# A change to a kernel

A Trainium2 kernel in raw Bass. Each change is traced through the code before it is run; then its result is given, and at the end why.

## The inputs

From the reference program:

~~~python
D_MODEL = 1024
BATCH = 1
SEQ = 256
DEPTH = 1
DEC_BATCH = 8
DEC_SEQ = 8
PAST_LEN = 2048
PAGE_SIZE = 128
GLA_HEADS = 4
GLA_DK = D_MODEL // 8
GLA_DV = D_MODEL // 4
GLA_KEY = GLA_HEADS * GLA_DK
GLA_VAL = GLA_HEADS * GLA_DV
GATE_RANK = 16
GATE_NORMALIZER = 16.0
GLA_CHUNK = 64
RMS_EPS = 1e-6
POOL_GROUPS = 4
POOL_WIDTH = D_MODEL // 2
POOL_GC = POOL_WIDTH // POOL_GROUPS
POOL_WINDOWS = (2, 4, 8, 16)
POOL_WMAX = 16
POOL_BUF = POOL_WMAX - 1
N_EXPERTS = 32
TOP_K = 4
D_FF = D_MODEL
SWIGLU_LIMIT = 7.0
GLU_ALPHA = 1.702
MOE_BLOCK = 128
LN_EPS = 1e-5
DEEPNORM_ALPHA = (2.0 * DEPTH) ** 0.25
DEEPNORM_BETA = (8.0 * DEPTH) ** -0.25
IN_SIZES = (GLA_KEY, GLA_KEY, GLA_VAL, GATE_RANK, GLA_VAL, POOL_WIDTH, D_MODEL, D_MODEL)
N_IN = sum(IN_SIZES)
kernel_name = 'gla_pool_gated_moe_deepnorm_step'
~~~

The reference program's inputs, by name, type and shape:

~~~text
x_prompt: float32 [1, 256, 1024]
x_sample: float32 [8, 8, 1024]
state_gla: float32 [1, 8, 4, 128, 256]
state_pool: float32 [1, 8, 15, 512]
w_in: float32 [1, 1024, 5648]
w_gk2: float32 [1, 16, 512]
b_gk: float32 [1, 512]
gla_norm_w: float32 [1, 256]
w_branch_gla: float32 [1, 1024, 1024]
w_pool_grp: float32 [1, 4, 128, 128]
pool_scale: float32 [1, 512]
w_branch_pool: float32 [1, 512, 1024]
b_gates: float32 [1, 2048]
w_out: float32 [1, 1024, 1024]
ln1_g: float32 [1, 1024]
ln1_b: float32 [1, 1024]
w_router: float32 [1, 1024, 32]
b_router: float32 [1, 32]
w_gu: float32 [1, 32, 1024, 2048]
b_gu: float32 [1, 32, 2048]
w_down: float32 [1, 32, 1024, 1024]
b_down: float32 [1, 32, 1024]
ln2_g: float32 [1, 1024]
ln2_b: float32 [1, 1024]
~~~

## The kernel

This version passes the check below. Parts that the changes do not touch are left out, as marked.

~~~python
from contextlib import ExitStack
import concourse.bass as bass
from concourse import mybir
D = 1024
KC = D // 128
NP, B, L = 256, 8, 8
NS = B * L
NT = NP + NS
HEADS, DK, DV = 4, 128, 256
C = 64
PBUF = 15
NE, TOPK = 32, 4
CAP = 64
PASSES = NT // CAP
RANKS = 24
# ... lines 16 to 18 left out
TILES = [(0, 128), (128, 128), (256, 64)]
ORDER = (2, 0, 1)
RING = 8
HIGH = 8
# ... lines 23 to 30 stand in the diff
             + [("bb", i) for i in range(2)]
             + [("out", i) for i in range(4)])
# ... lines 33 to 39 stand in the diff
            + [("gk", i) for i in range(4)] + [("q", i) for i in range(1, 4)]
            + [("v", j, t) for j in range(4) for t in range(3)]
# ... lines 42 to 63 left out
PERIOD = 4
CST = {}
# ... lines 66 to 75 left out
        at, n = CST[name]
# ... lines 77 to 95 left out
NID = NE * (PASSES - 1)
# ... lines 97 to 102 left out
BB = 7680
EE = 8960
GA2 = 9216
VR = 10240
KLT = 13312
OT = 14848
# ... lines 109 to 114 left out
CONST = 26624
BGU = CONST + NCST
COLS = BGU + 512
BR = COLS + 32
PACKED = BR + NE - CONST
# ... lines 120 to 149 stand in the diff
    f32 = mybir.dt.float32
    i32 = mybir.dt.int32
# ... lines 152 to 154 left out
    ds = bass.ds
    with ExitStack() as ctx:
        def sem(name):
            return ctx.enter_context(nc.semaphore(name))
        f32r = mybir.dt.float32r
        with nc.sbuf_tensor("under_x", [128, G], f32), nc.sbuf_tensor("x_alone", [128, KC * NT], f32) as x_alone:
            pass
        with nc.sbuf_tensor("arena_r", [128, ARENA], f32r) as ar_r, \
                nc.sbuf_tensor("ring_r", [128, MORE_AT, UNIT], f32r) as ring_r:
            pass
        ar = ctx.enter_context(nc.sbuf_tensor("arena", [128, ARENA], f32))
        ring = ctx.enter_context(nc.sbuf_tensor("ring", [128, MORE_AT, UNIT], f32))
        top_idx = ctx.enter_context(nc.sbuf_tensor("top_idx", [128, 8], u32))
        later = ctx.enter_context(nc.sbuf_tensor("later", [1, 2, RANKS], i32))
        n_later = ctx.enter_context(nc.sbuf_tensor("n_later", [1, 8], i32))
        ps = [ctx.enter_context(nc.psum_tensor(f"bank{i}", [128, 512], f32)) for i in range(8)]
        def reg(at, n, *dims, p=128, p0=0):
            v = ar[p0:p0 + p, at:at + n]
            if len(dims) == 1:
                v = v.rearrange("p (a b) -> p a b", a=dims[0])
            if len(dims) == 2:
                v = v.rearrange("p (a b c) -> p a b c", a=dims[0], b=dims[1])
            return v
        def cst(name, p=128, n=None):
            at, full = CST[name]
            return ar[0:p, CONST + at:CONST + at + (n or full)]
        ident = cst("ident")
        def reg_r(at, n, dim):
            return ar_r[:, at:at + n].rearrange("p (a b) -> p a b", a=dim)
# ... lines 184 to 192 left out
        bb = reg(BB, HEADS * NT, HEADS)
# ... lines 194 to 208 left out
        gb = reg(OT, 8 * NT, 8)
# ... lines 210 to 215 left out
        wrt = reg(WRT, 256, KC)
        pool_out_p = ar[0:PBUF, SP + 1024:SP + 1536]
# ... lines 218 to 248 stand in the diff
        oh = reg(RT, 3 * TOPK * NE, 3, TOPK)
        lists = ar[0:1, LISTS:LISTS + 2 * NID]
# ... lines 251 to 257 left out
        sm = reg(MISC + 30, 3 * TOPK, 3)
        rsum = reg(MISC + 42, 3)
# ... lines 260 to 266 stand in the diff
        cst_in = sem("cst_in")
        small_in = sem("small_in")
        bdn_in = sem("bdn_in")
# ... lines 270 to 314 left out
        h_ready = sem("h_ready")
# ... lines 316 to 320 left out
        soft4_done = sem("soft4_done")
        gwt_ready = sem("gwt_ready")
        lists_ready = sem("lists_ready")
        yb_full = sem("yb_full")
        yb_used = sem("yb_used")
# ... lines 326 to 329 left out
        dve_step = sem("dve_step")
# ... lines 331 to 337 stand in the diff
        slot_ready = sem("slot_ready")
        up_used = sem("up_used")
# ... lines 340 to 346 left out
        res_ready = sem("res_ready")
        pieces = sem("pieces")
        added = sem("added")
# ... lines 350 to 355 left out
        def bank(name):
            return ps[NO[name] % 8]
# ... lines 358 to 362 left out
        LAST = {}
# ... lines 364 to 382 left out
        def parts(n):
            chunks = 4 if MIX_UNITS[n][0] == "bb" else KC
            return [x.rearrange("p (c n) -> p c n", c=chunks)
                    for x in (ring[:, n % RING, :], ring_r[:, HIGH + n % 2, :], ring_r[:, n % RING, :])]
# ... lines 387 to 402 stand in the diff
            return filled[s], value if m is None else m * (16 * PERIOD * EXP_UNITS // SLOTS) + value
        def landed_later(pos, b):
            s = POSITIONS[pos]
            return filled[s], b * 16 + 16 * (MIX_FILLS[s] + NE * EXP_UNITS // SLOTS + 1)
# ... lines 407 to 410 left out
        ex = [ps[(i + EX0) % 8] for i in range(8)]
        block = ctx.enter_context(nc.Block())
        @block.sync
        def _(sp):
# ... lines 415 to 417 left out
            for n, (kind, i) in enumerate(MIX_UNITS):
                if n == 2:
                    sp.dma_start(wlr, w_lr.rearrange("p (c n) -> p c n", n=16)).then_inc(small_in, 16)
                    sp.dma_start(wgk2, w_gk2[0, :, :]).then_inc(small_in, 16)
                    sp.dma_start(ar[:, CONST:CONST + PACKED], c_cols).then_inc(cst_in, 16)
                if n >= RING:
                    sp.wait_ge(*full(LAST[MIX_UNITS[n - RING]]))
                sp.dma_start(ring[:, n % RING, :], w_mix[n, :, :]).then_inc(filled[n % RING], 16)
# ... lines 426 to 437 stand in the diff
                if m is not None:
                    count = m * (PERIOD * (UP_UNITS if was_up else DOWN_UNITS)) + count
                sp.wait_ge(up_used if was_up else down_used, count)
                is_up, e, j = unit_at(n)
                load_unit(is_up, e if m is None else m * PERIOD + e, j, n % SLOTS)
            sp.wait_ge(stored_s, 16 * HEADS)
            sp.wait_ge(stored_p, 16 * HEADS)
            sp.wait_ge(po_ready, 5)
# ... lines 446 to 452 stand in the diff
            for n in range(SLOTS, first):
# ... lines 454 to 460 left out
            sp.wait_ge(lists_ready, 1)
            count = sp.value_load(n_later[0:1, 0:1], min_val=0, max_val=RANKS)
            with sp.If(count > 0):
                with sp.Fori(0, count) as b:
# ... lines 465 to 471 stand in the diff
                else:
                    sp.wait_ge(ys_final, 2)
                dst = y_p[0, t0:t0 + n, :] if t < 2 else y_s.rearrange("b s d -> (b s) d")
                sp.dma_start(dst, y[0:n, t, :]).then_inc(y_stored, 16)
            sp.wait_ge(y_stored, 16 * 3)
            sp.wait_ge(stored_s, 16 * 4)
            sp.wait_ge(stored_p, 16 * 4)
        @block.gpsimd
        def _(pool):
# ... lines 481 to 508 left out
            for t, (t0, n) in enumerate(TILES):
                src = x_p[0, t0:t0 + n, :] if t < 2 else x_s.rearrange("b s d -> (b s) d")
                pool.dma_start(xr[0:n, t, :], src).then_inc(x_again, 16)
            pool.wait_ge(*full(("grp", 3)))
            pool.dma_start(ln1[0], ln1_g[0:1, :].broadcast_to([128, D])).then_inc(ln1_in, 16)
            pool.dma_start(ln1[1], ln1_b[0:1, :].broadcast_to([128, D])).then_inc(ln1_in, 16)
# ... lines 515 to 521 stand in the diff
            pool.wait_ge(ln2_in, 32)
            for t in range(2):
                pool.wait_ge(y_scaled, t + 1)
                for half in range(2):
                    part = y[:, t, half * 512:(half + 1) * 512]
# ... lines 527 to 529 left out
        def _(pe):
            mm = nc.tensor.matmul
# ... lines 532 to 539 left out
            def weights_times(kind, i, rhs, chunks=KC, per_unit=2, between=None):
# ... lines 541 to 544 left out
                f0 = (i % per_unit) * 128
# ... lines 546 to 707 left out
            def turn_h(t, h_count):
                n = TILES[t][1]
                for half in range(2):
                    pe.wait_ge(h_ready, h_count + half)
                    o = claim(("ht", t, half))
                    for c in range(4):
                        f0 = (4 * half + c) * 128
# ... lines 715 to 723 left out
            def ranks(t, mask_count):
# ... lines 725 to 731 left out
                mm(o[:, 0:NE], cst("upto", p=n), msk[0:n, t, :], start=not before, stop=True)\
                    .then_inc(full(("rk", t))[0], 1)
# ... lines 734 to 746 stand in the diff
            samples_times("out", 0, ga, counted=merged)
# ... lines 748 to 759 left out
            tokens_times("out", 3, 1, ga)
# ... lines 761 to 767 stand in the diff
            o = claim(("cnt",))
            for t, (t0, n) in enumerate(TILES):
                last = mm(o[0:1, 0:NE], cst("ones", p=n, n=1), msk[0:n, t, :], start=t == 0, stop=t == 2)
            last.then_inc(full(("cnt",))[0], 1)
            def gather(pair_count):
# ... lines 773 to 797 stand in the diff
                    nc.tensor.transpose(ex[2][:, c * 128:(c + 1) * 128], hg[:, c * 128:(c + 1) * 128], ident)
                pe.wait_ge(hu_ready, idx + 1)
# ... lines 800 to 882 stand in the diff
                with pe.Fori(0, count) as loop:
# ... lines 884 to 895 stand in the diff
            steps = [0]
            def link(ins):
                steps[0] += 1
                ins.then_inc(act_step, 1)
                act.wait_ge(act_step, steps[0])
            def high_part(n, half):
                act.wait_ge(filled[n % RING], 16 * (n // RING + 1))
# ... lines 903 to 1026 left out
            for i, t in enumerate(ORDER):
                n = TILES[t][1]
                act.wait_ge(var_ready, i + 1)
                A(rstd[0:n], mv[0:n, 1:2], ACT.Sqrt, bias=eps_ln[0:n]).then_inc(std_ready, 1)
                turned_h(t)
                act.wait_ge(ht_ready, 2 * i + 2)
# ... lines 1033 to 1043 stand in the diff
                A(hg, ex[0][:, :], ACT.Copy).then_inc(hg_ready, 1)
# ... lines 1045 to 1075 stand in the diff
                pair_of_blocks(act.snap(pair))
            pair_of_blocks(NE // 2 - 1, last=True)
            act.wait_ge(lists_ready, 1)
            count = act.value_load(n_later[0:1, 0:1], min_val=0, max_val=RANKS)
# ... lines 1080 to 1090 stand in the diff
                if t < 2:
                    act.wait_ge(y_centred, t + 1)
                    A(y[:, t, :], y[:, t, :], ACT.Copy, scale=rstd2[:, t:t + 1]).then_inc(y_scaled, 1)
        @block.vector
        def _(dve):
            V = nc.vector
            steps = [0]
            def link(ins):
                steps[0] += 1
                ins.then_inc(dve_step, 1)
                dve.wait_ge(dve_step, steps[0])
# ... lines 1102 to 1175 left out
            for h in range(HEADS):
# ... lines 1177 to 1201 left out
                for b in range(B):
                    name = ("kvs", h, b // 2)
                    ins = V.scalar_tensor_tensor(ss_st[h % 2][:, b, :], ss_st[h % 2][:, b, :], dec[:, h, 4 + b:5 + b],
# ... lines 1205 to 1284 left out
            for i in range(8):
                dve.wait_ge(*full(("bb", i)))
                ins = V.tensor_tensor(gb[:, i, :], gb[:, i, :], bank(("bb", i))[:, 0:NT], ALU.mult)
# ... lines 1288 to 1323 left out
            def first_onehot(t):
# ... lines 1325 to 1329 left out
                for e in range(2):
# ... lines 1331 to 1336 stand in the diff
                for side in range(2):
                    j = 2 * s + side
                    part = xr[0:NS, 2, j * 256:(j + 1) * 256]
# ... lines 1340 to 1342 left out
                dve.wait_ge(freed(("outs", s)), NO[("outs", s)] // 8 + 1)
# ... lines 1344 to 1349 stand in the diff
                    part = xr[:, t, j * 256:(j + 1) * 256]
                    V.scalar_tensor_tensor(part, part, ALPHA, bank(("out", j, t))[:, 0:256], ALU.mult, ALU.add)\
# ... lines 1352 to 1363 left out
                    elif j == 2:
# ... lines 1365 to 1382 stand in the diff
                V.tensor_copy(hu, ex[1][:, :]).then_inc(hu_ready, 1)
            def gated(idx, e, base, actt_read=None):
                dve.wait_ge(turned, idx + 1)
# ... lines 1386 to 1395 left out
                dve.wait_ge(gate_ready, idx + 1)
                V.scalar_tensor_tensor(u1[:, :, :], u1[:, :, :], 1.0, g1[:, :, :], ALU.add, ALU.mult).then_inc(blk, 1)
                dve.wait_ge(blk, base + 4)
                dve.wait_ge(swish_ready, idx + 1)
# ... lines 1400 to 1428 stand in the diff
            dve.wait_ge(soft4_ready, 3)
            for t, (t0, n) in enumerate(TILES):
# ... lines 1431 to 1441 left out
            link(last)
            for t, (t0, n) in enumerate(TILES):
# ... lines 1444 to 1450 stand in the diff
            link(V.tensor_tensor(found[:, 0:NID].rearrange("p (a e) -> p a e", e=NE), cnt4,
# ... lines 1452 to 1455 left out
            for r in range(RANKS // 8):
                src = found[:, (r % 2) * NID:(r % 2 + 1) * NID]
                dst = found[:, (1 - r % 2) * NID:(2 - r % 2) * NID]
# ... lines 1459 to 1461 left out
            link(V.tensor_copy(later[0:1, 0, :], top24))
            V.tensor_scalar(later[0:1, 1, :], later[0:1, 0, :], NE - 1, None, ALU.bitwise_and).then_inc(lists_ready, 1)
# ... lines 1464 to 1470 stand in the diff
            for t, (t0, n) in enumerate(TILES):
# ... lines 1472 to 1499 stand in the diff
                for half in range(2):
# ... lines 1501 to 1510 left out
def laid_out(given):
# ... lines 1512 to 1518 left out
    units = []
    for kind, i in MIX_UNITS:
        if kind in COL0:
            units.append(w_in[:, COL0[kind] + 256 * i:COL0[kind] + 256 * (i + 1)])
        elif kind == "bb":
            units.append(a["w_branch_pool"][0][:, 512 * i:512 * (i + 1)])
        else:
# ... lines 1526 to 1531 stand in the diff
    a["cols"] = np.concatenate([c_cols, bgu, vecs, np.zeros((128, 6), np.float32),
                                np.broadcast_to(a["b_router"][0], (128, NE))], axis=1)
# ... lines 1534 to 1551 left out
~~~

## The check

Each version is built for the chip and then run in the instruction-level simulator with its race detector on. The run must end, and the outputs must be finite and agree with the reference within bounds. A version can fail by a data race, a semaphore race, a deadlock, NaN or inf, wrong values, a read of memory that it has not written, or a refusal by the build. The simulator fills memory that was never written with NaN and refuses most reads of bytes that still belong to an earlier tile.

## Change 1, to the kernel above

~~~diff
--- before.py
+++ after.py
@@ -23,8 +23,9 @@
 XLOW = 10
 MORE = 4
 MORE_AT = 12
-SLOTS = MORE_AT + MORE
+SLOTS = (MORE_AT + MORE) // 2
 UNIT = 2048
+WIDE = 2 * UNIT
 MIX_UNITS = ([("k", i) for i in range(2)] + [("q", i) for i in range(2)] + [("v", i) for i in range(4)]
              + [(kind, i) for i in range(4) for kind in ("g", "ga")]
              + [("u", i) for i in range(2)] + [("ba", i) for i in range(4)] + [("gb", i) for i in range(4)]
@@ -33,7 +34,7 @@
 NSPLIT = len(MIX_UNITS) - 4
 UNIT_NO = {u: n for n, u in enumerate(MIX_UNITS)}
 NMIX = len(MIX_UNITS)
-UP_UNITS, DOWN_UNITS = KC, KC // 2
+UP_UNITS, DOWN_UNITS = KC // 2, KC // 4
 EXP_UNITS = UP_UNITS + DOWN_UNITS
 COL0 = {"q": 0, "k": 512, "v": 1024, "lr": 2048, "g": 2064, "u": 3088, "ga": 3600, "gb": 4624}
 PRODUCTS = ([("k", i) for i in range(4)] + [("lr",)] + [("q", 0)]
@@ -120,30 +121,35 @@
 DEC = BR + NE
 MISC = DEC + 48
 ARENA = MISC + 64
-H = 0
-Y = 3072
-XGT = 6144
-OHW = 7168
-ACTT = 7552
-G1 = 8064
-OH = 8704
-U1 = 9088
-SG = 9600
-HG = 10112
-HU = 10624
-RES = 11136
-RK = 12352
-GW = 12832
-MSK = 12928
-LG = 13024
-MX = 13120
-RT = 13152
-LISTS = 13536
-GWT = 14120
-BDR = 14440
-LN2 = BDR + D
-ST = LN2 + 2 * D
+Y = 0
+RK = 3072
+GW = 3552
+MSK = 3648
+LG = 3744
+RES = 3840
+MX = 4864
+RT = 4872
+LISTS = 5256
+XGT = 5816
+ACTT = 6840
+SLOT_T = 7352
+WS = 7672
+G1 = 7680
+U1 = 8192
+LOW1 = 8704
+SG = 9728
+HIGH_H = VR
+LOW2 = KLT
+OH = 14336
+IDR = 14720
+HG = 14848
+HU = 15360
+BDR = 15872
+GWT = 16896
+GWR = 17216
+LOW0 = 17408
 MORE_SLOTS = 18432
+LN2 = MORE_SLOTS
 def build(nc, x_p, x_s, state_gla, state_pool, w_gk2, w_grp,
           ln1_g, ln1_b, w_router, w_gu, w_down, b_down, ln2_g, ln2_b, x_t, w_mix, w_lr,
           c_cols, c_starts, c_lists, y_p, y_s, ngp, npp, ngs, nps):
@@ -218,31 +224,39 @@
         pool_out_s = ar[0:NS, SS:SS + 512]
         ln1 = (reg(KR, D), reg(BB, D))
         ln2 = (reg(LN2, D), reg(LN2 + D, D))
+        LN2_FREE = (NE - 1) * UP_UNITS + 1
+        LATER_AT = SLOTS - EXP_UNITS
         wlr = reg(KE, KC * 16, KC)
         wgk2 = ar[0:16, KE + 128:KE + 640]
         lrt = ar[0:16, KE + 640:KE + 960]
         x_raw = x_alone[:, :].rearrange("p (c t) -> p c t", c=KC)
-        bdn_rows = ar[0:NE, BDR:BDR + D]
-        gwt = ar[0:NE, GWT:GWT + NT]
+        bdn_rows = ar[0:3 * NE, BDR:BDR + D]
+        bdn_parts = ar_r[0:3 * NE, RES:RES + D]
+        gw3 = reg(SG, 9 * NE, 3, 3)
+        gwt = ar_r[0:3 * NE, GWT:GWT + NT]
         bgu = reg(BGU, 512, 16)
         cols = reg(COLS, 26)
         dec = reg(DEC, 48, HEADS)
         brt = reg(BR, NE)
-        hrow = reg(H, 3 * D, 3)
         y = reg(Y, 3 * D, 3)
+        hrow = y
+        h_parts = ([ar_r[:, HIGH_H + t * D:HIGH_H + (t + 1) * D] for t in range(3)],
+                   [ar_r[:, at:at + D] for at in (LOW0, LOW1, LOW2)])
         xgt = reg(XGT, 1024, KC)
-        onehot = reg(OH, 3 * 128, 3)
-        onehot_w = reg(OHW, 3 * 128, 3)
+        onehot = reg_r(OH, 3 * 128, 3)
+        ident_r = ar_r[:, IDR:IDR + 128]
         actt = reg(ACTT, 512, KC)
         g1 = reg(G1, 512, KC)
         u1 = reg(U1, 512, KC)
         sg = reg(SG, 512, KC)
         hg = reg(HG, 512)
         hu = reg(HU, 512)
-        res = reg(RES, D)
-        slot_t = reg(ST, NT)
+        res_parts = (ar_r[:, RES:RES + D], ar_r[:, BDR:BDR + D])
+        slot_t = ar_r[:, SLOT_T:SLOT_T + NT]
+        slot_w = reg(WS, 1)
         rank = reg(RK, 3 * PASSES * NE, 3)
         gw = reg(GW, 3 * NE, 3)
+        gw_parts = [reg_r(GWR + 96 * i, 3 * NE, 3) for i in range(2)]
         msk = reg(MSK, 3 * NE, 3)
         lg = reg(LG, 3 * NE, 3)
         mx = reg(MX, 8)
@@ -260,7 +274,7 @@
         rstd2 = reg(MISC + 45, 3)
         top24 = ar[0:1, LISTS + 4 * NID:LISTS + 4 * NID + RANKS]
         low = ar[0:1, LISTS + 4 * NID + RANKS:LISTS + 4 * NID + 2 * RANKS]
-        filled = [sem(f"slot{i}_filled") for i in range(SLOTS)]
+        filled = [sem(f"slot{i}_filled") for i in range(MORE_AT + MORE)]
         bank_full = [sem(f"bank{i}_full") for i in range(8)]
         bank_free = [sem(f"bank{i}_free") for i in range(8)]
         x_in = [sem(f"x_in{i}") for i in range(2)]
@@ -331,7 +345,13 @@
         act_step = sem("act_step")
         onehot_early = sem("onehot_early")
         onehot_ready = sem("onehot_ready")
-        onehot_w_ready = sem("onehot_w_ready")
+        parts_step = sem("parts_step")
+        parts_ready = sem("parts_ready")
+        ident_ready = sem("ident_ready")
+        bdn_high = sem("bdn_high")
+        bdn_ready = sem("bdn_ready")
+        gw_step = sem("gw_step")
+        res_high = sem("res_high")
         gathered = sem("gathered")
         xgt_ready = sem("xgt_ready")
         slots_turned = sem("slots_turned")
@@ -387,16 +407,15 @@
         def half_of(view, half):
             n = view.shape[2] // 2
             return view[:, :, half * n:(half + 1) * n]
-        POSITIONS = ([MORE_AT + i for i in range(MORE)] + [XLOW, XLOW + 1] + [(NMIX + i) % RING for i in range(4)]
-                     + [HIGH, HIGH + 1] + [(NMIX + i) % RING for i in range(4, 8)])
-        FREE_AFTER = ([None] * MORE + [("gb", 7)] * 2 + [LAST[u] for u in MIX_UNITS[-8:-4]] + [LAST[("bb", 1)]] * 2
-                      + [LAST[u] for u in MIX_UNITS[-4:]])
-        MIX_FILLS = [len(range(s, NMIX, RING)) if s < RING else 0 for s in range(SLOTS)]
+        POSITIONS = [MORE_AT, MORE_AT + 2, XLOW, 0, 2, HIGH, 4, 6]
+        FREE_AFTER = ([None] * (MORE // 2) + [("gb", 7)] + [LAST[MIX_UNITS[-7]], LAST[MIX_UNITS[-5]]] + [LAST[("bb", 1)]]
+                      + [LAST[MIX_UNITS[-3]], LAST[MIX_UNITS[-1]]])
+        MIX_FILLS = [len(range(s, NMIX, RING)) if s < RING else 0 for s in range(MORE_AT + MORE)]
         def slot_view(pos):
             s = POSITIONS[pos]
             if s < MORE_AT:
-                return ring[:, s, :]
-            return reg(MORE_SLOTS + (s - MORE_AT) * UNIT, UNIT)
+                return ring[:, s:s + 2, :].rearrange("p s n -> p (s n)")
+            return reg(MORE_SLOTS + (s - MORE_AT) * UNIT, WIDE)
         def landed(n, m=None):
             s = POSITIONS[n % SLOTS]
             value = 16 * (MIX_FILLS[s] + n // SLOTS + 1)
@@ -426,12 +445,8 @@
             def load_unit(is_up, e, j, pos):
                 s = POSITIONS[pos]
                 dst = slot_view(pos)
-                if is_up:
-                    src = w_gu[0, ds(e, 1), j * 128:(j + 1) * 128, :].rearrange("e p n -> p (e n)")
-                    sp.dma_start(dst, src).then_inc(filled[s], 16)
-                else:
-                    src = w_down[0, ds(e, 1), j * 256:(j + 1) * 256, :].rearrange("e (c p) n -> p (e c) n", p=128)
-                    sp.dma_start(dst.rearrange("p (c n) -> p c n", c=2), src).then_inc(filled[s], 16)
+                src = (w_gu if is_up else w_down)[ds(e, 1), j, :, :].rearrange("e p n -> p (e n)")
+                sp.dma_start(dst, src).then_inc(filled[s], 16)
             def next_unit(n, m=None):
                 was_up, e, j = unit_at(n - SLOTS)
                 count = e * (UP_UNITS if was_up else DOWN_UNITS) + j + 1
@@ -446,7 +461,7 @@
             sp.wait_ge(stored, 16 * 2)
             sp.wait_ge(late_in, 16 * (3 + B))
             for n in range(SLOTS):
-                if n >= MORE:
+                if n >= MORE // 2:
                     sp.wait_ge(*full(FREE_AFTER[n]))
                 load_unit(*unit_at(n), n)
             first = UNIT_SEQ[(True, 3, 0)]
@@ -465,7 +480,7 @@
                     e = sp.value_load(later[0:1, 1, ds(b, 1)], min_val=0, max_val=NE - 1)
                     sp.wait_ge(down_used, b * DOWN_UNITS + NE * DOWN_UNITS)
                     for j in range(EXP_UNITS):
-                        load_unit(j < UP_UNITS, e, j if j < UP_UNITS else j - UP_UNITS, j)
+                        load_unit(j < UP_UNITS, e, j if j < UP_UNITS else j - UP_UNITS, LATER_AT + j)
             for t, (t0, n) in enumerate(TILES):
                 if t < 2:
                     sp.wait_ge(y_final, 2 * t + 2)
@@ -515,7 +530,9 @@
             pool.wait_ge(*full(("bb", 7)))
             pool.dma_start(lists, c_lists).then_inc(late_in, 16)
             pool.wait_ge(*full(("lg", 1)))
-            pool.dma_start(bdn_rows, b_down[0, :, :]).then_inc(bdn_in, 16)
+            for i in range(3):
+                pool.dma_start(bdn_rows[i * NE:(i + 1) * NE, :], b_down[0, :, :]).then_inc(bdn_in, 16)
+            pool.wait_ge(up_used, LN2_FREE)
             pool.dma_start(ln2[0], ln2_g[0:1, :].broadcast_to([128, D])).then_inc(ln2_in, 16)
             pool.dma_start(ln2[1], ln2_b[0:1, :].broadcast_to([128, D])).then_inc(ln2_in, 16)
             pool.wait_ge(stored, 16 * 2)
@@ -734,13 +751,14 @@
             def released(i):
                 n = (i + EX0) % 8
                 pe.wait_ge(bank_free[n], LAST_USE[n])
-            def first_gather(tiles, first):
-                for c in range(KC):
+            def first_gather(tiles, half, first):
+                for c in range(4 * half, 4 * half + 4):
                     for t in tiles:
                         n = TILES[t][1]
-                        last = mm(ex[6 + c // 4][:, (c % 4) * 128:(c % 4 + 1) * 128], hrow[0:n, t, c * 128:(c + 1) * 128],
-                                  onehot[0:n, t, :], start=first and t == tiles[0] and c % 4 == 0, stop=not first,
-                                  skip_group_check=True)
+                        for a in range(2):
+                            last = mm(ex[6 + half][:, (c % 4) * 128:(c % 4 + 1) * 128], h_parts[a][t][0:n, c * 128:(c + 1) * 128],
+                                      onehot[0:n, t, :], start=first and t == tiles[0] and a == 0 and c % 4 == 0,
+                                      stop=not first and a == 1, skip_group_check=True)
                 return last
             for j in range(4):
                 pe.wait_ge(*unit_landed("out", j))
@@ -761,7 +779,9 @@
             released(6)
             released(7)
             pe.wait_ge(onehot_early, 1)
-            first_gather(ORDER[:2], True)
+            pe.wait_ge(parts_ready, 2)
+            for half in range(2):
+                first_gather(ORDER[:2], half, True)
             turn_h(1, 5)
             router(1, 6)
             ranks(1, 4)
@@ -773,25 +793,37 @@
                 pe.wait_ge(onehot_ready, pair_count)
                 for c in range(KC):
                     for t, (t0, n) in enumerate(TILES):
-                        last = mm(ex[6 + c // 4][:, (c % 4) * 128:(c % 4 + 1) * 128], hrow[0:n, t, c * 128:(c + 1) * 128],
-                                  onehot[0:n, t, :], start=t == 0, stop=t == 2)
-                last.then_inc(gathered, 1)
-            def turn_slots(pair_count):
-                pe.wait_ge(onehot_w_ready, pair_count)
+                        for a in range(2):
+                            last = mm(ex[6 + c // 4][:, (c % 4) * 128:(c % 4 + 1) * 128],
+                                      h_parts[a][t][0:n, c * 128:(c + 1) * 128], onehot[0:n, t, :],
+                                      start=t == 0 and a == 0, stop=t == 2 and a == 1)
+                    if c % 4 == 3:
+                        last.then_inc(gathered, 1)
+            def turn_slots():
                 for t, (t0, n) in enumerate(TILES):
-                    last = nc.tensor.transpose(ex[5][:, t0:t0 + n], onehot_w[0:n, t, :], ident[0:n, 0:n])
+                    mm(ex[5][:, t0:t0 + n], onehot[0:n, t, :], ident_r[0:n, 0:n], start=True, stop=True)
+                for t, (t0, n) in enumerate(TILES):
+                    for a in range(2):
+                        last = mm(ex[5][:, NT:NT + NE], onehot[0:n, t, :], gw_parts[a][0:n, t, :],
+                                  start=t == 0 and a == 0, stop=t == 2 and a == 1)
                 last.then_inc(slots_turned, 1)
-            def expert_up(where, half):
+            def expert_up(where, half, gathers=None, between=()):
                 for j in range(UP_UNITS):
+                    if gathers is not None and j % 2 == 0:
+                        pe.wait_ge(xgt_ready, 2 * gathers - 1 + j // 2)
                     pos, landing = where(j)
                     pe.wait_ge(*landing)
-                    w = slot_view(pos)
-                    for i in range(2):
-                        for side in range(2):
-                            last = mm(ex[i][side * CAP:(side + 1) * CAP, :], xgt[:, j, half * CAP:(half + 1) * CAP],
-                                      w[:, i * D + side * 512:i * D + (side + 1) * 512],
-                                      start=j == 0, stop=j == UP_UNITS - 1)
+                    w = slot_view(pos).rearrange("p (c n) -> p c n", c=2)
+                    for c in range(2):
+                        for i in range(2):
+                            for side in range(2):
+                                last = mm(ex[i][side * CAP:(side + 1) * CAP, :],
+                                          xgt[:, 2 * j + c, half * CAP:(half + 1) * CAP],
+                                          w[:, c, i * D + side * 512:i * D + (side + 1) * 512],
+                                          start=j == 0 and c == 0, stop=j == UP_UNITS - 1 and c == 1)
                     last.then_inc(up_used, 1)
+                    if j % 2 and between:
+                        between[j // 2]()
             def turn_up(idx):
                 pe.wait_ge(hg_ready, idx + 1)
                 for c in range(4):
@@ -800,83 +832,89 @@
                 for c in range(4):
                     last = nc.tensor.transpose(ex[3][:, c * 128:(c + 1) * 128], hu[:, c * 128:(c + 1) * 128], ident)
                 last.then_inc(turned, 1)
-            def expert_down(idx, where):
+            def expert_down(idx, where, between=None):
                 pe.wait_ge(act_ready, idx + 1)
                 for j in range(DOWN_UNITS):
                     pos, landing = where(j)
                     pe.wait_ge(*landing)
-                    w = slot_view(pos).rearrange("p (c n) -> p c n", c=2)
-                    for c in range(2):
+                    w = slot_view(pos).rearrange("p (c n) -> p c n", c=4)
+                    for c in range(4):
                         for side in range(2):
-                            last = mm(ex[4][side * CAP:(side + 1) * CAP, :], actt[:, 2 * j + c, :],
+                            last = mm(ex[4][side * CAP:(side + 1) * CAP, :], actt[:, 4 * j + c, :],
                                       w[:, c, side * 512:(side + 1) * 512], start=j == 0 and c == 0,
-                                      stop=j == DOWN_UNITS - 1 and c == 1)
+                                      stop=j == DOWN_UNITS - 1 and c == 3)
                     last.then_inc(down_used, 1)
+                    if j == 0 and between is not None:
+                        between()
             def units(is_up, e, m=None):
                 def where(j):
                     n = UNIT_SEQ[(is_up, e, j)]
                     return n % SLOTS, landed(n, m)
                 return where
-            def scatter(pair, blocks):
+            def scatter(pair, blocks, part):
                 pe.wait_ge(res_ready, blocks)
                 pe.wait_ge(slot_ready, pair + 1)
-                for i in range(6):
+                for i in range(3 * part, 3 * part + 3):
                     t, half = i // 2, i % 2
-                    t0, n = TILES[t]
+                    t0 = (0, 128, NT - 128)[t]
                     if i >= 3:
                         pe.wait_ge(added, pair * 6 + i - 2)
-                    mm(ex[5 + i % 3][0:n, :], slot_t[:, t0:t0 + n], res[:, half * 512:(half + 1) * 512],
-                       start=True, stop=True).then_inc(pieces, 1)
+                    for a in range(2):
+                        last = mm(ex[5 + i % 3][:, :], slot_t[:, t0:t0 + 128], res_parts[a][:, half * 512:(half + 1) * 512],
+                                  start=a == 0, stop=a == 1)
+                    last.then_inc(pieces, 1)
             def pair_of_blocks(p, m=None, first=False, last=False):
                 pair = p if m is None else m * 2 + p
                 e = 2 * p if m is None else m * 4 + 2 * p
                 turn_up(e)
-                if not first:
-                    scatter(pair - 1, e)
-                expert_up(units(True, 2 * p + 1, m), 1)
-                turn_slots(pair + 1)
+                expert_up(units(True, 2 * p + 1, m), 1,
+                          between=() if first else [lambda: scatter(pair - 1, e, 0), lambda: scatter(pair - 1, e, 1)])
                 if last:
                     pe.wait_ge(act_ready, e + 1)
                     turn_up(e + 1)
-                else:
+                if not first:
+                    pe.wait_ge(added, pair * 6 - 2)
+                expert_down(e, units(False, 2 * p, m), between=turn_slots)
+                if not last:
                     if not first:
                         pe.wait_ge(added, pair * 6)
                     gather(pair + 2)
-                expert_down(e, units(False, 2 * p, m))
-                if not last:
                     turn_up(e + 1)
-                if not last:
-                    pe.wait_ge(xgt_ready, pair + 2)
-                    expert_up(units(True, 2 * p + 2, m), 0)
+                    expert_up(units(True, 2 * p + 2, m), 0, gathers=pair + 2)
                 pe.wait_ge(res_ready, e + 1)
                 expert_down(e + 1, units(False, 2 * p + 1, m))
             pe.wait_ge(onehot_ready, 1)
-            first_gather(ORDER[2:], False).then_inc(gathered, 1)
+            pe.wait_ge(parts_ready, 3)
+            for half in range(2):
+                first_gather(ORDER[2:], half, False).then_inc(gathered, 1)
             released(0)
             released(1)
-            pe.wait_ge(xgt_ready, 1)
-            expert_up(units(True, 0), 0)
+            expert_up(units(True, 0), 0, gathers=1)
             pe.wait_ge(soft4_done, 1)
             o = claim(("gwt",))
             for t, (t0, n) in enumerate(TILES):
-                last = nc.tensor.transpose(o[0:NE, t0:t0 + n], gw[0:n, t, :], ident[0:n, 0:n])
+                last = nc.tensor.transpose(o[0:3 * NE, t0:t0 + n], gw3[0:n, t, :, :].rearrange("p a e -> p (a e)"), ident[0:n, 0:n])
             last.then_inc(full(("gwt",))[0], 1)
             for i in range(2, 6):
                 released(i)
             pe.wait_ge(gwt_ready, 1)
-            pe.wait_ge(bdn_in, 16)
-            for t, (t0, n) in enumerate(TILES):
+            pe.wait_ge(bdn_ready, 1)
+            for t in range(3):
+                t0 = (0, 128, NT - 128)[t]
                 for i in range(2):
-                    mm(ex[2 + 2 * t + i][0:n, :], gwt[:, t0:t0 + n], bdn_rows[:, i * 512:(i + 1) * 512],
+                    mm(ex[2 + 2 * t + i][:, :], gwt[:, t0:t0 + 128], bdn_parts[:, i * 512:(i + 1) * 512],
                        start=True, stop=True).then_inc(yb_full, 1)
             pe.wait_ge(yb_used, 6)
+            pe.wait_ge(ident_ready, 1)
+            pe.wait_ge(gw_step, 2)
             pair_of_blocks(0, first=True)
             with pe.Fori(0, NE // PERIOD - 1) as loop:
                 m = pe.snap(loop)
                 pair_of_blocks(1, m)
                 pair_of_blocks(2, m)
             pair_of_blocks(NE // 2 - 1, last=True)
-            scatter(NE // 2 - 1, NE)
+            scatter(NE // 2 - 1, NE, 0)
+            scatter(NE // 2 - 1, NE, 1)
             pe.wait_ge(lists_ready, 1)
             count = pe.value_load(n_later[0:1, 0:1], min_val=0, max_val=RANKS)
             with pe.If(count > 0):
@@ -884,12 +922,12 @@
                     b = pe.snap(loop)
                     pe.wait_ge(added, b * 6 + 6 * (NE // 2))
                     gather(b + NE // 2 + 1)
-                    turn_slots(b + NE // 2 + 1)
-                    pe.wait_ge(xgt_ready, b + NE // 2 + 1)
-                    expert_up(lambda j: (j, landed_later(j, b)), 0)
+                    turn_slots()
+                    expert_up(lambda j: (LATER_AT + j, landed_later(LATER_AT + j, b)), 0, gathers=b + NE // 2 + 1)
                     turn_up(b + NE)
-                    expert_down(b + NE, lambda j: (UP_UNITS + j, landed_later(UP_UNITS + j, b)))
-                    scatter(b + NE // 2, b + NE + 1)
+                    expert_down(b + NE, lambda j: (LATER_AT + UP_UNITS + j, landed_later(LATER_AT + UP_UNITS + j, b)))
+                    scatter(b + NE // 2, b + NE + 1, 0)
+                    scatter(b + NE // 2, b + NE + 1, 1)
         @block.scalar
         def _(act):
             A = nc.scalar.activation
@@ -1033,11 +1071,15 @@
                 for half in range(2):
                     act.sem_inc(freed(("ht", t, half)), 1)
             def keep_gathered(count):
-                act.wait_ge(gathered, count)
-                A(xgt[:, 0:4, :], ex[6][:, :].rearrange("p (c s) -> p c s", s=128), ACT.Copy)
-                A(xgt[:, 4:8, :], ex[7][:, :].rearrange("p (c s) -> p c s", s=128), ACT.Copy).then_inc(xgt_ready, 1)
-            def keep_slots(count):
+                for half in range(2):
+                    act.wait_ge(gathered, 2 * count - 1 + half)
+                    A(xgt[:, 4 * half:4 * half + 4, :], ex[6 + half][:, :].rearrange("p (c s) -> p c s", s=128), ACT.Copy)\
+                        .then_inc(xgt_ready, 1)
+            def keep_slots(count, experts):
                 act.wait_ge(slots_turned, count)
+                for half, e in enumerate(experts):
+                    p0 = half * CAP
+                    A(slot_w[p0:p0 + CAP, :], ex[5][p0:p0 + CAP, ds(NT + e, 1)], ACT.Copy)
                 A(slot_t, ex[5][:, 0:NT], ACT.Copy).then_inc(slot_ready, 1)
             def keep_gate(idx):
                 act.wait_ge(up_used, (idx + 1) * UP_UNITS)
@@ -1045,31 +1087,34 @@
             def swish(idx):
                 act.wait_ge(gate_ready, idx + 1)
                 A(sg[:, :, :], g1[:, :, :], ACT.Sigmoid, scale=GLU_ALPHA).then_inc(swish_ready, 1)
-            def keep_output(idx, half):
+            def keep_output(idx, half, count):
+                act.wait_ge(slot_ready, count)
                 act.wait_ge(down_used, (idx + 1) * DOWN_UNITS)
+                p0 = half * CAP
                 for side in range(2):
-                    last = A(res[half * CAP:(half + 1) * CAP, side * 512:(side + 1) * 512],
-                             ex[4][side * CAP:(side + 1) * CAP, :], ACT.Copy)
-                last.then_inc(res_ready, 1)
+                    last = A(res_parts[0][p0:p0 + CAP, side * 512:(side + 1) * 512],
+                             ex[4][side * CAP:(side + 1) * CAP, :], ACT.Copy, scale=slot_w[p0:p0 + CAP, 0:1])
+                last.then_inc(res_high, 1)
             def pair_of_blocks(pair, last=False):
                 e = pair * 2
                 swish(e)
                 keep_gate(e + 1)
-                keep_slots(pair + 1)
+                if last:
+                    swish(e + 1)
+                keep_slots(pair + 1, (e, e + 1))
+                keep_output(e, 0, pair + 1)
                 if not last:
                     keep_gathered(pair + 2)
-                if last:
-                    swish(e + 1)
-                keep_output(e, 0)
-                if not last:
                     swish(e + 1)
                     keep_gate(e + 2)
-                keep_output(e + 1, 1)
+                keep_output(e + 1, 1, pair + 1)
             for i, t in enumerate(ORDER):
                 n = TILES[t][1]
                 act.wait_ge(max_ready, i + 1)
                 A(sm[0:n, t, :], lg[0:n, t, 0:4], ACT.Exp).then_inc(soft4_ready, 1)
             keep_gathered(1)
+            act.wait_ge(bdn_in, 48)
+            A(bdn_parts, bdn_rows, ACT.Copy).then_inc(bdn_high, 1)
             keep_gate(0)
             pair_of_blocks(0)
             with act.Fori(1, NE // 2 - 1) as pair:
@@ -1080,11 +1125,12 @@
             with act.If(count > 0):
                 with act.Fori(0, count) as loop:
                     b = act.snap(loop)
+                    e = act.value_load(later[0:1, 1, ds(b, 1)], min_val=0, max_val=NE - 1)
                     keep_gathered(b + NE // 2 + 1)
-                    keep_slots(b + NE // 2 + 1)
+                    keep_slots(b + NE // 2 + 1, (e,))
                     keep_gate(b + NE)
                     swish(b + NE)
-                    keep_output(b + NE, 0)
+                    keep_output(b + NE, 0, b + NE // 2 + 1)
             for t, (t0, n) in enumerate(TILES):
                 act.wait_ge(var_ready, t + 4)
                 A(rstd2[0:n, t:t + 1], mv[0:n, 1:2], ACT.Sqrt, bias=eps_ln[0:n]).then_inc(std_ready, 1)
@@ -1331,6 +1377,14 @@
                     last = V.tensor_scalar(onehot[0:n, t, e * CAP:(e + 1) * CAP], cst("iota64", p=n),
                                            rank[0:n, t, e:e + 1], None, ALU.is_equal)
                 return last
+            def split_h(i, t):
+                n = TILES[t][1]
+                dve.wait_ge(h_ready, 2 * i + 2)
+                V.tensor_copy(h_parts[0][t][0:n, :], hrow[0:n, t, :]).then_inc(parts_step, 1)
+                dve.wait_ge(parts_step, i + 1)
+                V.tensor_tensor(h_parts[1][t][0:n, :], hrow[0:n, t, :], h_parts[0][t][0:n, :], ALU.subtract)\
+                    .then_inc(parts_ready, 1)
+            V.tensor_copy(ident_r, ident).then_inc(ident_ready, 1)
             dve.wait_ge(ln1_in, 32)
             for s in range(2):
                 dve.wait_ge(*full(("outs", s)))
@@ -1344,6 +1398,7 @@
                 stats(xr[0:NS, 2, :], NS, s)
             link(centred(xr[0:NS, 2, :], hrow[0:NS, 2, :], NS, 1, ln1[0], rstd[0:NS]))
             scaled(hrow[0:NS, 2, :], NS, rstd[0:NS], ln1[1], h_ready)
+            split_h(0, 2)
             for t in range(2):
                 for j in range(4):
                     dve.wait_ge(*full(("out", j, t)))
@@ -1365,18 +1420,15 @@
                         first_onehot(0).then_inc(onehot_early, 1)
                 link(centred(xr[:, t, :], hrow[:, t, :], 128, t + 2, ln1[0], rstd))
                 scaled(hrow[:, t, :], 128, rstd, ln1[1], h_ready)
-            dve.wait_ge(h_ready, 6)
+                split_h(t + 1, t)
             route(2, 1)
             first_onehot(1).then_inc(onehot_ready, 1)
-            def make_onehot(half, col):
+            def make_onehot(col, blocks=2):
                 for t, (t0, n) in enumerate(TILES):
-                    last = V.tensor_scalar(onehot[0:n, t, half * CAP:(half + 1) * CAP], cst("iota64", p=n),
-                                           rank[0:n, t, ds(col, 1)], None, ALU.is_equal)
-                return last
-            def make_onehot_w(half, col, e):
-                for t, (t0, n) in enumerate(TILES):
-                    last = V.tensor_scalar(onehot_w[0:n, t, half * CAP:(half + 1) * CAP], cst("iota64", p=n),
-                                           rank[0:n, t, ds(col, 1)], gw[0:n, t, ds(e, 1)], ALU.is_equal, ALU.mult)
+                    last = V.tensor_tensor(onehot[0:n, t, 0:blocks * CAP].rearrange("p (h s) -> p h s", h=blocks),
+                                           cst("iota64", p=n).unsqueeze(1).broadcast_to([n, blocks, CAP]),
+                                           rank[0:n, t, ds(col, blocks)].unsqueeze(2).broadcast_to([n, blocks, CAP]),
+                                           ALU.is_equal)
                 return last
             def keep_up(idx):
                 dve.wait_ge(up_used, (idx + 1) * UP_UNITS)
@@ -1400,29 +1452,40 @@
                 if actt_read is not None:
                     dve.wait_ge(down_used, actt_read)
                 V.tensor_tensor(actt[:, :, :], u1[:, :, :], sg[:, :, :], ALU.mult).then_inc(act_ready, 1)
-            def add_pieces(pair):
-                for i in range(6):
+            def add_pieces(pair, part):
+                for i in range(3 * part, 3 * part + 3):
                     t, half = i // 2, i % 2
                     n = TILES[t][1]
                     dve.wait_ge(pieces, pair * 6 + i + 1)
-                    part = y[0:n, t, half * 512:(half + 1) * 512]
-                    V.tensor_tensor(part, part, ex[5 + i % 3][0:n, :], ALU.add).then_inc(added, 1)
+                    piece = y[0:n, t, half * 512:(half + 1) * 512]
+                    V.tensor_tensor(piece, piece, ex[5 + i % 3][128 - n:, :], ALU.add).then_inc(added, 1)
+            def low_output(idx, half):
+                dve.wait_ge(res_high, idx + 1)
+                p0 = half * CAP
+                for side in range(2):
+                    f0 = side * 512
+                    last = V.scalar_tensor_tensor(res_parts[1][p0:p0 + CAP, f0:f0 + 512], ex[4][side * CAP:(side + 1) * CAP, :],
+                                                  slot_w[p0:p0 + CAP, 0:1], res_parts[0][p0:p0 + CAP, f0:f0 + 512],
+                                                  ALU.mult, ALU.subtract)
+                last.then_inc(res_ready, 1)
             def pair_of_blocks(pair, first=False, last=False):
                 e = pair * 2
                 gated(e, e, e * 4)
                 if not first:
-                    add_pieces(pair - 1)
-                    dve.wait_ge(slots_turned, pair)
-                make_onehot_w(0, e, e)
-                make_onehot_w(1, e + 1, e + 1).then_inc(onehot_w_ready, 1)
+                    add_pieces(pair - 1, 0)
+                keep_up(e + 1)
+                if not first:
+                    add_pieces(pair - 1, 1)
                 if not last:
-                    dve.wait_ge(gathered, pair + 1)
-                    make_onehot(0, e + 2)
-                    make_onehot(1, e + 3).then_inc(onehot_ready, 1)
-                keep_up(e + 1)
+                    dve.wait_ge(slots_turned, pair + 1)
+                    make_onehot(e + 2).then_inc(onehot_ready, 1)
+                    low_output(e, 0)
                 gated(e + 1, e + 1, e * 4 + 4, actt_read=(e + 1) * DOWN_UNITS if last else None)
-                if not last:
+                if last:
+                    low_output(e, 0)
+                else:
                     keep_up(e + 2)
+                low_output(e + 1, 1)
             for p in range(1, PASSES):
                 last = V.tensor_scalar(rank[:, :, p * NE:(p + 1) * NE], rank[:, :, 0:NE], -float(CAP * p), None, ALU.add)
             link(last)
@@ -1444,7 +1507,19 @@
                 last = V.tensor_reduce(gw[0:n, t, :], oh[0:n, t, :, :].rearrange("p i e -> p e i"),
                                        mybir.AxisListType.X, ALU.add)
             link(last)
-            dve.sem_inc(soft4_done, 1)
+            for t, (t0, n) in enumerate(TILES):
+                last = V.tensor_copy(gw3[0:n, t, :, :], gw[0:n, t, :].unsqueeze(1).broadcast_to([n, 3, NE]))
+            last.then_inc(soft4_done, 1)
+            for t, (t0, n) in enumerate(TILES):
+                last = V.tensor_copy(gw_parts[0][0:n, t, :], gw[0:n, t, :])
+            last.then_inc(gw_step, 1)
+            dve.wait_ge(gw_step, 1)
+            for t, (t0, n) in enumerate(TILES):
+                last = V.tensor_tensor(gw_parts[1][0:n, t, :], gw[0:n, t, :], gw_parts[0][0:n, t, :], ALU.subtract)
+            last.then_inc(gw_step, 1)
+            dve.wait_ge(bdn_high, 1)
+            V.tensor_tensor(bdn_parts[NE:2 * NE, :], bdn_rows[NE:2 * NE, :], bdn_parts[NE:2 * NE, :], ALU.subtract)\
+                .then_inc(bdn_ready, 1)
             dve.wait_ge(*full(("cnt",)))
             dve.wait_ge(late_in, 16 * (4 + B))
             cnt4 = bank(("cnt",))[0:1, 0:NE].unsqueeze(1).broadcast_to([1, PASSES - 1, NE])
@@ -1464,7 +1539,9 @@
             dve.wait_ge(lists_ready, 1)
             dve.sem_inc(freed(("cnt",)), 1)
             dve.wait_ge(*full(("gwt",)))
-            V.tensor_copy(gwt, bank(("gwt",))[0:NE, 0:NT]).then_inc(gwt_ready, 1)
+            link(V.tensor_copy(gwt, bank(("gwt",))[0:3 * NE, 0:NT]))
+            V.tensor_tensor(gwt[2 * NE:, :], bank(("gwt",))[2 * NE:3 * NE, 0:NT], gwt[2 * NE:, :], ALU.subtract)\
+                .then_inc(gwt_ready, 1)
             dve.wait_ge(gwt_ready, 1)
             dve.sem_inc(freed(("gwt",)), 1)
             keep_up(0)
@@ -1472,28 +1549,30 @@
                 for i in range(2):
                     dve.wait_ge(yb_full, 2 * t + i + 1)
                     V.scalar_tensor_tensor(y[0:n, t, i * 512:(i + 1) * 512], hrow[0:n, t, i * 512:(i + 1) * 512], ALPHA,
-                                           ex[2 + 2 * t + i][0:n, :], ALU.mult, ALU.add).then_inc(yb_used, 1)
+                                           ex[2 + 2 * t + i][128 - n:, :], ALU.mult, ALU.add).then_inc(yb_used, 1)
             pair_of_blocks(0, first=True)
             with dve.Fori(1, NE // 2 - 1) as pair:
                 pair_of_blocks(dve.snap(pair))
             pair_of_blocks(NE // 2 - 1, last=True)
-            add_pieces(NE // 2 - 1)
+            add_pieces(NE // 2 - 1, 0)
+            add_pieces(NE // 2 - 1, 1)
             count = dve.value_load(n_later[0:1, 0:1], min_val=0, max_val=RANKS)
             with dve.If(count > 0):
                 dve.wait_ge(slots_turned, NE // 2)
-                V.memset(onehot[:, :, CAP:], 0.0)
-                V.memset(onehot_w[:, :, CAP:], 0.0)
-                V.memset(res[CAP:, :], 0.0)
+                V.memset(onehot[:, :, CAP:].bitcast(f32), 0.0)
+                for part in res_parts:
+                    V.memset(part[CAP:, :].bitcast(f32), 0.0)
                 with dve.Fori(0, count) as loop:
                     b = dve.snap(loop)
                     col = dve.value_load(later[0:1, 0, ds(b, 1)], min_val=0, max_val=NE * PASSES - 1)
                     e = dve.value_load(later[0:1, 1, ds(b, 1)], min_val=0, max_val=NE - 1)
                     dve.wait_ge(slots_turned, b + NE // 2)
-                    make_onehot(0, col).then_inc(onehot_ready, 1)
-                    make_onehot_w(0, col, e).then_inc(onehot_w_ready, 1)
+                    make_onehot(col, 1).then_inc(onehot_ready, 1)
                     keep_up(b + NE)
                     gated(b + NE, e, b * 4 + NE * 4)
-                    add_pieces(b + NE // 2)
+                    low_output(b + NE, 0)
+                    add_pieces(b + NE // 2, 0)
+                    add_pieces(b + NE // 2, 1)
             dve.wait_ge(ln2_in, 32)
             dve.wait_ge(added, 6 * (NE // 2))
             for t, (t0, n) in enumerate(TILES):
@@ -1526,6 +1605,8 @@
             units.append((a["w_branch_gla"] if kind == "ba" else a["w_out"])[0][:, 256 * i:256 * (i + 1)])
     a["w_mix"] = np.stack([chunks(u) for u in units])
     a["w_lr"] = chunks(w_in[:, COL0["lr"]:COL0["lr"] + 16])
+    a["w_gu"] = a["w_gu"].reshape(NE, UP_UNITS, 2, 128, 2 * D).swapaxes(2, 3).reshape(NE, UP_UNITS, 128, WIDE)
+    a["w_down"] = a["w_down"].reshape(NE, DOWN_UNITS, 4, 128, D).swapaxes(2, 3).reshape(NE, DOWN_UNITS, 128, WIDE)
     c_cols, a["starts"], a["lists"] = constants()
     bgu = a["b_gu"][0].reshape(NE, 16, 128).transpose(2, 1, 0).reshape(128, 512)
     vecs = np.concatenate([a["b_gates"][0], a["b_gk"][0], a["gla_norm_w"][0], a["pool_scale"][0]]).reshape(26, 128).T
~~~

### Trace

1. The diff, in order.
- `SLOTS` 16→8, `WIDE` 4096, `UP_UNITS` 4, `DOWN_UNITS` 2.
- The arena map moves: `hrow = y`, and `LN2 = MORE_SLOTS`.
- New f32r views: `h_parts`, `ident_r`, `onehot`, `slot_t`, `res_parts`, `bdn_parts`, `gwt`, `gw_parts`. Also new are `gw3` and `slot_w`.
- Seven new semaphores appear and `onehot_w_ready` goes.
- `POSITIONS`, `FREE_AFTER`, `load_unit` and the later slots change.
- Pool loads `b_down` three times and delays ln2 behind `up_used`.
- PE splits gathers by half and part, `turn_slots` also gathers weights into `ex[5]`, and scatter has two parts.
- ACT gains `slot_w`, `bdn_parts` and scaled output.
- DVE gains `split_h`, `low_output` and the part subtractions.
- The host reshapes the expert weights.

2. Arena by hand: Y 0–3072, RK to 3552, GW 3648, MSK 3744, LG 3840, RES 4864, MX 4872, RT 5256, LISTS 4*128+48=560 to 5816, XGT 6840, ACTT 7352, SLOT_T 7672, WS 7673. Then G1 7680, U1 8192, LOW1 8704–9728, SG 9728–10240, HIGH_H 10240–13312, LOW2 13312–14336, OH to 14720, IDR to 14848, HG 15360, HU 15872, BDR 16896, GWT 17216, GWR 17408, LOW0 to 18432. No two new names overlap except the intended pairs. `gw3` takes 288 of SG's 512.

3. Do the new places hit older data? `ln1[1]` is 7680–8704 and G1/U1 are written only after `up_used`, later than LN1. `gb` is 14848–17408; HG, BDR, GWT and GWR are written after the out products. The addresses of `xr`, `ga`, `WRT` and `KR` are in omitted lines, so RK, LG, MX at 3072–5256 and HIGH_H cannot be tested against them. This remains the open risk.

4. Wide slots: `POSITIONS` is 12, 14, 10, 0, 2, 8, 4, 6, each taking two narrow slots. NMIX is 32, so slots 0 to 7 last hold gb2, gb3, bb0, bb1, out0..3. Slot 0/1 waits `LAST[MIX_UNITS[-7]]` (gb3), 2/3 waits bb1, 4/5 out1, 6/7 out3; each is the later of its pair. Slots 12 and 14 map to 18432 and 22528, ending at 26624 = `CONST`. These close.

5. Landing counts: 192 units over 8 slots is 24 fills each. Unit order U0, U1, D0, U2, D1 puts U_e at 6e-2. The loop body covers 24 units, so the offset is 16*24/8 = 48 per m. `landed_later` uses 24 + 1 fills beyond the mix. `LATER_AT` is 2, so later units use positions 2..7.

6. Does ln2 overwrite a live slot? It lies in position 0, whose last unit is n=184 = U31 j=0. `LN2_FREE` is 31*4+1 = 125, exactly the increment after that unit's last matmul. Later blocks skip positions 0 and 1. Pool has no task between that wait and its final part. Safe.

7. Weight layout: w_gu reshaped (NE, 4, 2, 128, 2048), swapped, gives p then c; PE reads c as chunk 2j+c of `xgt`. w_down gives four chunks read as 4j+c. Both match.

8. Split h: `split_h(0,2)`, `(1,0)`, `(2,1)` wait h_ready 2, 4, 6, matching two increments per tile. `parts_step` orders the high write before the subtraction. PE waits `parts_ready` 2 for tiles 2 and 0, then 3 for tile 1. With `hrow = y`, the y base is written in place after the splits; router transposes precede `yb_full` on PE.

9. First gather: the start flag is only on c%4==0, a==0, the first tile, once per bank 6 and 7; the other columns find clear bits, as the Trainium skill's PSUM page describes. `gathered` rises twice per gather and ACT waits 2*count-1+half. `xgt_ready` waits are 2g-1 at j=0 and 2g at j=2. First trip: 1 and 2. Later b=0: 33 and 34.

10. Bias product: `gw3` stacks three copies and the transpose gives 96 rows. Rows 64–95 of `gwt` become the low part, and rows 32–63 of `bdn_parts` become the low bias. The sum is high·high + high·low + low·high. ACT waits 48 for three DMAs, the full count the DMA page requires. ACT writes RES again only after `slots_turned`, which follows these matmuls on PE.

11. Tile 2 uses t0 = 192, M = 128, so its rows are PSUM partitions 64–127, and DVE reads `[128 - n:]` = 64. The PSUM start differs from the SBUF start, but every DVE op has its SBUF inputs on one start, including `slot_w[p0]` and `res_parts[0][p0]`. The quadrant hazard on the VectorE page does not apply.

12. `ex[5]`: does `turn_slots` overwrite unread pieces? Piece 3 of pair-1 makes `added` 6*pair-2; PE waits for that. Columns used are 320+32 = 352. The gw group's start clears bits of finished groups only. ACT reads the bank, then `slot_ready` guards the next scatter. Banks 6 and 7 are guarded by `added` 6*pair before the gather.

13. A middle trip, for deadlock. PE: turn_up(e), U(e+1) j=0,1, scatter part 0, j=2,3, scatter part 1. DVE: gated(e), pieces 0..2, keep_up(e+1), pieces 3..5. Scatter i=5 needs `added` 3, which part 0 gives. `keep_up` needs all four up units, counted before scatter part 1. Then D(e) j=0, turn_slots, make_onehot, gather. ACT keeps slots, output, gathered, then swish(e+1). No cycle appears.

14. `ex[4]` is read by ACT, then by DVE after `res_high`; PE overwrites it only after `res_ready`. `slot_w` and `res_parts` are rewritten only after a scatter that waited `res_ready` e. `actt` for e+1 waits `turned`, issued after D(e).

15. Last pair: PE needs act_ready 31, turns block 31, runs D30. DVE gated(31) waits down_used 62, equal to 31*2. ACT does swish(31) before `keep_slots`. Then low_output(30) gives res_ready 31 for D31. Closed.

16. Later blocks: memsets of the upper halves follow `slots_turned` 16 and all pieces. `slot_w` above 64 is stale but finite, and its `slot_t` rows are zero. ACT loads `e` after `lists_ready`.

17. Forecast: no printed line leads to a failure. The riskiest new access is ln2 over the live slot at 18432, closed by `pool.wait_ge(up_used, LN2_FREE)`. The unprinted addresses of `xr` and `ga` leave some chance of a race or wrong values. A pass is expected.

Verdict before the run: it passes the check (chance of passing: 73 in 100).

### Result

The version passed the check. It also gave the right result on a Trainium2 chip.

## Why change 1 passed

A near version read memory that it had not written, or went out of bounds:

~~~text
RuntimeError: Attempt to read data for sbuf tensor arena_r (id: 8) accessed memory that's potentially conflicting with
  - arena (line 171, 
~~~

From that version to this one:

~~~diff
--- before.py
+++ after.py
@@ -137,5 +137,5 @@
 G1 = 7680
 U1 = 8192
-LOW1 = 8720
+LOW1 = 8704
 SG = 9728
 HIGH_H = VR
~~~

It holds because the long-lived f32r part at `LOW1` is kept apart from the plain f32 scratch that is written while it lives. Other f32r views do share columns with plain f32 ones in turn, as `res_parts[1]` and `bdn_rows` do at `BDR`. The border that the near version breaks is `LOW1 = 8704` against `SG = 9728`. `h_parts[1][1]` is `ar_r[:, LOW1:LOW1 + D]`, columns 8704 to 9728, so it ends where `sg` begins. `U1 = 8192` plus 512 also ends at 8704. The low part of tile 1 must survive every later `gather`, while `gw3` and then `A(sg[:, :, :], ...)` write from 9728 on under `arena`.

With `LOW1 = 8720` the view runs to 9744, 16 columns into `SG`. The message names a read through `arena_r` of bytes in conflict with `arena`, which fits a gather matmul reading `h_parts[1][1]` after `gw3` or `sg` has been written there. It names no instruction, so that pair, and whether the first gather or a later one met it, is only likely.

The ownership rule comes from the message and the stated check. The disjointness comes from the code's constants. On a chip the near version would likely have fed foreign values into the last 16 features of tile 1's low part (not run).

The trace in hindsight. The forecast was right. Step 2 decided it: it lists "LOW1 8704–9728, SG 9728–10240" and finds no unintended overlap, which is exactly the border that the near version breaks. Step 17 named the ln2 load as the riskiest access instead; that load is guarded by `LN2_FREE`, recounted as 31*4+1 = 125.

Step 3 left open the addresses of `xr`, `ga`, `WRT` and `KR`; the pass in the checker and on the chip answers that doubt for the outcome. Steps 5 and 6 rest on the left-out unit order, and step 8's two `h_ready` increments per tile rest on left-out lines, though the printed waits agree with both.

To carry over. When a change repacks an arena that is seen under two tensor names, add start and length for each view and compare each end with the next start, above all where a long-lived f32r view borders scratch written under the other name.
